# A change to a kernel

A Trainium2 kernel in raw Bass for eight cores. Each change is traced through the code before it is run; then its result is given, and at the end why.

## The inputs

From the reference program:

~~~python
D_MODEL = 1024
BATCH = 1
SEQ = 1024
DEPTH = 1
CHUNK = 64
N_META = 16
N_HEADS = 8
HEAD_DIM = 64
V_HEAD_DIM = 2 * HEAD_DIM
QK_COLS = N_HEADS * 2 * HEAD_DIM
ATTN_WIDTH = N_HEADS * V_HEAD_DIM
ROPE_DIMS = HEAD_DIM // 4
ROPE_THETA = 500000.0
Q_BLOCK = 128
NEG_INF = -1e30
CONV_WIDTH = D_MODEL
CONV_K = 31
SPLIT_IDX = [QK_COLS, 2 * QK_COLS, 2 * QK_COLS + ATTN_WIDTH,
             2 * QK_COLS + ATTN_WIDTH + 2 * CONV_WIDTH]
IN_COLS = 2 * QK_COLS + ATTN_WIDTH + 2 * CONV_WIDTH + 2 * D_MODEL
PEER_HEADS = 8
PEER_KEYS = 128
PEER_N = PEER_KEYS * PEER_KEYS
PEER_DKEY = 256
PEER_TOPK = 16
PEER_TOKEN_BLOCK = 128
LN_EPS = 1e-5
DEEPNORM_ALPHA = (2 * DEPTH) ** 0.25
DEEPNORM_BETA = (8 * DEPTH) ** -0.25
kernel_name = "hybrid_diffattn_conformer_peer_block"
~~~

The reference program's inputs, by name, type and shape, before any split over the cores:

~~~text
x: float32 [1, 1024, 1024]
meta: float32 [16, 1024]
ln_in_g: float32 [1024]
ln_in_b: float32 [1024]
w_in: float32 [1, 1024, 7168]
b_in: float32 [1, 7168]
lambda_q1: float32 [1, 64]
lambda_k1: float32 [1, 64]
lambda_q2: float32 [1, 64]
lambda_k2: float32 [1, 64]
subln_g: float32 [1, 128]
w_attn_proj: float32 [1, 1024, 1024]
dw_kernel: float32 [1, 31, 1024]
dw_bias: float32 [1, 1024]
conv_ln_g: float32 [1, 1024]
conv_ln_b: float32 [1, 1024]
w_conv_proj: float32 [1, 1024, 1024]
b_conv_proj: float32 [1, 1024]
w_out: float32 [1, 1024, 1024]
b_out: float32 [1, 1024]
ln1_g: float32 [1, 1024]
ln1_b: float32 [1, 1024]
peer_wq: float32 [1, 1024, 2048]
peer_subkeys: float32 [1, 8, 2, 128, 128]
peer_u: float32 [1, 16384, 1024]
peer_v: float32 [1, 16384, 1024]
ln2_g: float32 [1, 1024]
ln2_b: float32 [1, 1024]
~~~

## The kernel

This version passes the check below. Parts that the changes do not touch are left out, as marked.

~~~python
import math
import concourse.bass as bass
from concourse import mybir
F32 = mybir.dt.float32
F32R = mybir.dt.float32r
U32 = mybir.dt.uint32
ACT = mybir.ActivationFunctionType
ALU = mybir.AluOpType
AX = mybir.AxisListType
CORES = 8
P = 128
D = 1024
KD = D // P
T = 1024
M = 16
L = T + M
CHUNK = 64
HEADS = 8
HD = 64
ROT = HD // 8
TAPS = 31
PAD = TAPS - 1
# ... lines 23 to 25 left out
TILES = T // P + 1
BANK = 512
# ... lines 28 to 34 left out
META = PAD + T
# ... lines 36 to 64 left out
        self.raw, self.hi, self.lo, self.landed, self.made = [], [], [], [], []
# ... lines 66 to 80 left out
class Chain:
    def __init__(self, eng, sem):
        self.eng, self.sem, self.n = eng, sem, 0
    def mark(self, ins):
        ins.then_inc(self.sem, 1)
        self.n += 1
        return self.n
    def then(self, ins):
        self.eng.wait_ge(self.sem, self.mark(ins))
# ... lines 90 to 95 left out
def encoder_block(nc, A, out):
    def sem(name):
        return nc.alloc_semaphore(name=name)
    base = 16512
    def place(name, shape, at, dt=F32):
        return nc.alloc_sbuf_tensor_at(name, shape, dt, offset=base + at)
    KB = 1024
# ... lines 103 to 107 left out
    VA = KT + HALF * L * 4
    hT = place("hT", [P, 2, KD, COLS], X, F32R)
    hT_hi, hT_lo = hT[:, 0, :, :], hT[:, 1, :, :]
    kT = place("kT", [P, HALF, L], KT)
    v_sb = place("v_sb", [P, TILES, BANK], VA)
    W = VA + TILES * BANK * 4
    h_own = place("h_own", [P, D], W)
    UP = W + 4 * KB
    u_pad = place("u_pad", [P, KD, PAD + P], UP)
    YC = UP + KD * (PAD + P) * 4
    y_conv = place("y_conv", [P, KD, P], YC)
    MK = YC + 4 * KB
    kmask = place("kmask", [P, L], MK, F32R)
    PR = MK + L * 4
# ... lines 122 to 131 left out
    SM = QT + 6 * KB + 64
# ... lines 133 to 149 left out
    zT_hi, zT_lo = (x[:, :, 704:704 + P] for x in (hT_hi, hT_lo))
# ... lines 151 to 154 left out
    z = place("z", [P, KD, P], YC)
    o_sq = place("o_sq", [P, 2, HALF, P], YC)
# ... lines 157 to 167 left out
    h1T_hi = place("h1T_hi", [P, KD, P], TAIL + 4 * KB, F32R)
    h1T_lo = place("h1T_lo", [P, KD, P], TAIL + 8 * KB, F32R)
# ... lines 170 to 174 left out
    h1T = place("h1T", [P, KD, P], X + 44 * KB)
# ... lines 176 to 195 left out
    at = SM
    def small(name, shape, dt=F32):
        nonlocal at
        n = 4
        for x in shape[1:]:
            n *= x
        h = place(name, shape, at, dt)
        at += (n + 31) // 32 * 32
        return h
    cos_t = small("cos_t", [P, TILES, ROT])
    sin_t = small("sin_t", [P, TILES, ROT])
# ... lines 207 to 215 stand in the diff
    sub_g = small("sub_g", [P, 2])
    stats = small("stats", [P, 2, 6])
    mv = small("mv", [P, 2, 2])
    std = small("std", [P, 2, 2])
    negmax = small("negmax", [P, 2])
    sums = small("sums", [P, 2, 2])
    rr = small("rr", [P, 2, 2])
    o_ms = small("o_ms", [P, 5, HEADS])
    iota = small("iota", [P, KEYS])
    eps = small("eps", [P, 1])
    ln_sum = small("ln_sum", [P, 2, 3])
    PS = nc.alloc_psum_tensor("ps", [P, 8, BANK], F32)
    raw_in = [sem(f"raw_in{j}") for j in range(SLOTS)]
    hi_made, lo_made, used = sem("hi_made"), sem("lo_made"), sem("used")
    first_in, rope_in, mask_in, param_in = sem("first_in"), sem("rope_in"), sem("mask_in"), sem("param_in")
    qkb_in, vb_in = sem("qkb_in"), sem("vb_in")
    x_first = [sem("x_first0"), sem("x_first1")]
    x_in = [sem("x_in0"), sem("x_in1")]
    x_used, ln_var, ln_std, ln_xn = sem("x_used"), sem("ln_var"), sem("ln_std"), sem("ln_xn")
    ln_tr, ln_hi, ln_lo = sem("ln_tr"), sem("ln_hi"), sem("ln_lo")
    chain, act_chain, eps_set = sem("chain"), sem("act_chain"), sem("eps_set")
# ... lines 237 to 243 stand in the diff
    y_tr, y_ev, y_var, y_std, y_hat = (sem("y_" + x) for x in ("tr", "ev", "var", "std", "hat"))
    z_tr, z_s, z_hi, z_lo = (sem("z_" + x) for x in ("tr", "s", "hi", "lo"))
    tgb_in, cdb_in, ga_ev, ga_th = (sem(x) for x in ("tgb_in", "cdb_in", "ga_ev", "ga_th"))
    o_small, o_var, o_std, o_norm = (sem("o_" + x) for x in ("small", "var", "std", "norm"))
    o_biased = sem("o_biased")
    o_tr, o_hi, o_lo = (sem("o_" + x) for x in ("tr", "hi", "lo"))
    m_done, m_tr, m_hi, m_lo, m_late = (sem("m_" + x) for x in ("done", "tr", "hi", "lo", "late"))
    o_late = sem("o_late")
    ln1_in, r_var, r_std, h1_done = (sem(x) for x in ("ln1_in", "r_var", "r_std", "h1_done"))
    h_tr, h_hi, h_lo, h_all = (sem("h_" + x) for x in ("tr", "hi", "lo", "all"))
    sub_in = sem("sub_in")
    qy_ev, qy_tr, qy_tev, qy_s, qy_sev = (sem("qy_" + x) for x in ("ev", "tr", "tev", "s", "sev"))
    cv_found, cv_exp, picked, p_tr, p_ev = (sem(x) for x in ("cv_found", "cv_exp", "picked", "p_tr", "p_ev"))
    ge, g_mm, g_ev = (sem(x) for x in ("ge", "g_mm", "g_ev"))
    hot_dve, hot_act, hot_bare = (sem(x) for x in ("hot_dve", "hot_act", "hot_bare"))
    vt, cf_done, ch, cl = sem("vt"), sem("cf_done"), sem("ch"), sem("cl")
    ln2_in, f_first, f_var, f_std = (sem(x) for x in ("ln2_in", "f_first", "f_var", "f_std"))
    f_done, f_out = sem("f_done"), sem("f_out")
# ... lines 262 to 271 left out
    def hi(i):
        return part_slot[ring.hi[i]][:, :]
    def lo(i):
        return part_slot[ring.lo[i]][:, :]
# ... lines 276 to 281 left out
    W_AT = [(5, j * P) for j in range(4)] + [(6, P + j * P) for j in range(3)] + [(5, 0), (5, P)]
    W_RUNS = [(0, 4), (4, 3), (7, 2)]
    AHEAD = (2, 2)
    FILL = 7
    def fill_bank(g):
        return FILL if g < len(FILL_GROUPS) - 1 else 4
    def half_tiles(bank, f, n=P):
        return PS[:, bank, :].rearrange("p (k c) -> p k c", k=4)[:, :, 0:n]
    LN_ROWS = [P] * 8 + [PAD + M]
    def ln_cols(j):
# ... lines 292 to 297 stand in the diff
        return b % 3 != 2
    def batch_count(b):
        return len([x for x in range(b + 1) if scaled_by_act(x) == scaled_by_act(b)])
    def fused(x):
        return x % 8 in (3, 6)
# ... lines 303 to 306 left out
    def qkv_done(eng, half, u):
        first = qkv_first(half)
        if u == 0:
            eng.wait_ge(used, first + 4)
        elif u == TILES:
            eng.wait_ge(used, first + 8)
        elif u == 2 * TILES:
# ... lines 314 to 319 stand in the diff
        @block.sync
        def _(sp):
            sp.dma_start(xin[:, 0, :], A["x"][0]).then_inc(x_first[0], 16)
            for dst, src in ((ln_g[:, :], row(A["ln_in_g"])), (ln_b[:, :], row(A["ln_in_b"])),
                             (identity[:, :], A["identity"])):
                sp.dma_start(dst, src).then_inc(first_in, 16)
# ... lines 326 to 337 left out
            for f in range(2):
                w = slice(f * BANK, f * BANK + BANK)
# ... lines 340 to 343 left out
        def _(pool):
            for dst, src in ((cos_t[:, :, :], A["rope_cos"]), (sin_t[:, :, :], A["rope_sin"])):
                pool.dma_start(dst, src).then_inc(rope_in, 16)
            for j in range(2, TILES):
# ... lines 348 to 350 left out
                else:
                    pool.dma_start(xin[0:PAD + M, j % 2, :], A["halo_meta"]).then_inc(x_in[j % 2], 16)
                if j == 2:
                    pool.dma_start(qk_bias[:, :], row(A["qk_bias"][0])).then_inc(qkb_in, 16)
            for dst, src in ((mask_raw[:, :], A["kmask"]), (qsel_raw[:, :], A["qsel"])):
                pool.dma_start(dst, src).then_inc(mask_in, 16)
            for dst, src in ((chan[:, :, :], A["chan"]), (taps[:, :, :], A["taps"]), (hmask[:, :], A["hmask"]),
# ... lines 358 to 360 left out
                pool.dma_start(dst, src).then_inc(param_in, 16)
# ... lines 362 to 364 left out
            def bias_rows(dst, name, halves, count):
                for g, half_row in zip(halves, dst):
                    pool.dma_start(half_row[:, :], row(A[name][g * BANK:g * BANK + BANK])).then_inc(count, 16)
            bias_rows(tg, "gate_bias", range(4), tgb_in)
            for dst, name, count in ((cd, "b_conv_proj", cdb_in), (v_bias, "v_bias", vb_in), (out_bias, "b_out", ln1_in),
                                     (ln1_g, "ln1_g", ln1_in), (ln1_b, "ln1_b", ln1_in)):
                bias_rows(dst, name, range(2), count)
# ... lines 372 to 374 left out
        def _(pe):
            def three(dst, w_hi, w_lo, x_hi, x_lo, first, last):
# ... lines 377 to 379 left out
            def project(dst, x_hi, x_lo, first_chunk, quarters=range(4), halves=None):
                for q in quarters:
# ... lines 382 to 385 left out
                    for e in range(2):
                        k = 2 * q + e
                        w = slice(e * BANK, e * BANK + BANK)
                        ins = three(dst, x_hi[:, k, :], x_lo[:, k, :], hi(c)[:, w], lo(c)[:, w], k == 0, k == KD - 1)
                    ins.then_inc(used, 1)
            def whole(dst, xs, c, first, last):
                pe.wait_ge(raw_in[ring.raw[c]], ring.landed[c])
                for e in range(2):
                    ins = nc.tensor.matmul(dst, xs[e], raw(c)[:, e * BANK:e * BANK + BANK], start=first and e == 0,
                                           stop=last and e == 1)
                ins.then_inc(used, 1)
            def turn_half(src, f, banks, done, count):
                pe.wait_ge(done, f + 1)
                for k in range(4):
                    ins = nc.tensor.transpose(PS[:, banks[f], k * P:k * P + P],
                                              src[:, (4 * f + k) * P:(4 * f + k + 1) * P], identity[:, :])
                ins.then_inc(count, 1)
            def turn(src, banks, count):
                for f in range(2):
                    for k in range(4):
                        ins = nc.tensor.transpose(PS[:, banks[f], k * P:k * P + P],
                                                  src[:, (4 * f + k) * P:(4 * f + k + 1) * P], identity[:, :])
                    ins.then_inc(count, 1)
            def turn_ln(j):
                n = LN_ROWS[j]
                src = h_own[:, :] if j == 0 else xn[:, j % 2, :]
# ... lines 412 to 414 left out
                for f in range(2):
                    for k in range(4):
                        ins = nc.tensor.transpose(PS[:, ln_bank(f), k * P:k * P + n],
                                                  src[0:n, (4 * f + k) * P:(4 * f + k + 1) * P], identity[0:n, 0:n])
                    ins.then_inc(ln_tr, 1)
            pe.wait_ge(first_in, 48)
            def glu_piece(x):
# ... lines 422 to 426 left out
                both = PS[:, FILL, 0:2 * n].rearrange("p (s t) -> p s t", s=2)
                for k in range(KD):
                    w = slice(k * P, k * P + P)
                    if k == KD - 1:
                        nc.tensor.matmul(PS[:, FILL, 0:n], lo(c)[:, w], hT_hi[:, k, 0:n], start=False, stop=False)
                    ins = nc.tensor.matmul(both, hi(c)[:, w], hT[:, :, k, 0:n], start=k == 0, stop=k == KD - 1)
                    if k < KD - 1:
                        nc.tensor.matmul(PS[:, FILL, 0:n], lo(c)[:, w], hT_hi[:, k, 0:n], start=False, stop=False)
                ins.then_inc(used, 1)
            own_hi, own_lo = (x[:, :, OWN:OWN + P] for x in (hT_hi, hT_lo))
            def branch_piece(x):
                g, q = divmod(x, 4)
                conv = FILL_GROUPS[g][0] == "conv"
                if g == len(FILL_GROUPS) - 1:
                    pe.wait_ge(at_ex, 4 * HALF)
                elif g and q == 0:
                    pe.wait_ge(ga_ev, g)
                if conv and q == 0:
# ... lines 445 to 457 stand in the diff
                for q in range(4):
                    c = first + q
                    pe.wait_ge(lo_made, ring.made[c])
# ... lines 461 to 466 stand in the diff
                        ins.then_inc(used, 1)
                if not one:
                    ins.then_inc(pj, 1)
            def turn_qk(half, u):
                _, n = tile_cols(unit_tile(u))
                pe.wait_ge(qk_rope, half * 10 + u + 1)
                if u >= 2:
                    pe.wait_ge(tk_ev, half * 10 + u - 1)
# ... lines 475 to 477 left out
                ins.then_inc(tk, 1)
            def scores(half, h):
                g = half * HALF + h
                def run(m, i, at, last):
                    r = slice(m * HD, m * HD + HD)
                    c, n = KEY_RUNS[m][i]
                    if at == 0:
# ... lines 485 to 493 left out
                for i in range(2):
                    for at in range(2):
                        for m in range(2):
                            run(m, i, at, at_s if m == 0 and i == 1 and at == 1 else None)
# ... lines 498 to 500 left out
            def turn_weights(half, h, runs):
# ... lines 502 to 506 left out
                for b in runs:
# ... lines 508 to 510 left out
                    for j in range(j0, j0 + count):
                        n = P if j < TILES - 1 else M
                        bank, at = W_AT[j]
                        ins = nc.tensor.transpose(PS[0:n, bank, at:at + P], prob[:, 1, j * P:j * P + n],
                                                  identity[:, :])
                    ins.then_inc(at_tr, 1)
            def sum_values(half, h):
                g = half * HALF + h
                for j in range(TILES):
                    if j == 0:
                        pe.wait_ge(at_wt, 3 * g + 2)
                    elif j == W_RUNS[2][0]:
                        pe.wait_ge(at_wt, 3 * g + 3)
                    n = P if j < TILES - 1 else M
                    ins = nc.tensor.matmul(PS[:, 6, 0:P], wT[0:n, j, :], v_sb[0:n, j, h * P:h * P + P],
# ... lines 526 to 528 left out
            for half in range(2):
# ... lines 530 to 534 left out
                for u in range(2 * TILES + 1):
# ... lines 536 to 539 left out
                    qkv_unit(half, u)
                    if half == 1 and u == 2 * TILES - 1:
                        pe.wait_ge(conv_done, 2 * (TAPS - 1))
                        pe.wait_ge(at_oev, HALF)
                        pe.wait_ge(glu_copied, 2 * KD)
# ... lines 545 to 556 stand in the diff
                    turn(y_tok, (5, 6), z_tr)
                fill = branch_piece if half else glu_piece
                ahead = AHEAD[half]
                for x in range(ahead):
                    fill(x)
# ... lines 562 to 584 left out
            def early(dst, x_hi, x_lo, first_chunk, first, last):
                for e in range(2):
                    c = first_chunk + e
                    pe.wait_ge(lo_made, ring.made[c])
                    for y in range(2):
                        k, w = 2 * e + y, slice(y * BANK, y * BANK + BANK)
                        ins = three(dst, x_hi[:, k, :], x_lo[:, k, :], hi(c)[:, w], lo(c)[:, w], first and k == 0,
                                    last and k == 3)
                    ins.then_inc(used, 1)
            def late(dst, x, first_chunk, first, last):
                for e in range(2):
                    whole(dst, [x[:, 2 * e + y, :] for y in range(2)], first_chunk + e, first and e == 0, last and e == 1)
# ... lines 597 to 657 left out
            for i in range(C_V - C_U):
# ... lines 659 to 676 left out
                elif i >= COEFS and i - COEFS in (0, 2):
# ... lines 678 to 680 left out
            def second(i, f):
# ... lines 682 to 684 left out
                w = slice(f * BANK, f * BANK + BANK)
                return three(PS[:, 4 + f, :], c_hi[:, b % 2, j, :], c_lo[:, b % 2, j, :], hi(c)[:, w], lo(c)[:, w],
# ... lines 687 to 700 left out
        def _(act):
            made = 0
            def high(upto):
                nonlocal made
                for i in range(made, min(upto, CHUNKS)):
                    if i in WHOLE:
                        continue
# ... lines 708 to 710 left out
                    nc.scalar.activation(hi(i), raw(i), ACT.Copy).then_inc(hi_made, 1)
                made = max(made, min(upto, CHUNKS))
            c = Chain(act, act_chain)
            def ln_moments(j):
# ... lines 715 to 719 left out
                nc.scalar.activation(mv[0:n, u, 0:1], total, ACT.Copy, scale=1.0 / D)
                c.then(nc.scalar.activation(shift, total, ACT.Copy, scale=-1.0 / D))
                c.then(nc.scalar.activation(xn[0:n, u, :], xin[0:n, u, :], ACT.Square, bias=shift, accum_out=square))
                nc.scalar.activation(std[0:n, u, 1:2], square, ACT.Sqrt, bias=eps[0:n, :],
                                     scale=1.0 / D).then_inc(ln_std, 1)
            def root(j):
                act.wait_ge(ln_var, j + 1)
                n, u = LN_ROWS[j], j % 2
                nc.scalar.activation(std[0:n, u, 1:2], std[0:n, u, 0:1], ACT.Sqrt).then_inc(ln_std, 1)
            def high_ln(j):
# ... lines 730 to 737 stand in the diff
                    act.wait_ge(turned, f + 1)
                    nc.scalar.activation(dst[:, 4 * f:4 * f + 4, :], half_tiles(banks[f], f), ACT.Copy,
                                         scale=scale).then_inc(count, 1)
            def glu_out(j):
# ... lines 742 to 745 left out
            def tap_products(upto):
                nonlocal taken
                for x in range(taken, min(upto, 2 * TAPS)):
                    if fused(x):
                        continue
# ... lines 751 to 753 left out
                    for y in range(4):
                        j = 4 * q + y
                        src = u_pad[:, j, k:k + P]
                        if k == 0:
                            ins = nc.scalar.activation(y_conv[:, j, :], src, ACT.Identity, bias=chan[:, 2, j:j + 1],
                                                       scale=taps[:, j, 0:1])
                        else:
                            ins = nc.scalar.activation(prod[q][:, y, :], src, ACT.Copy, scale=taps[:, j, k:k + 1])
# ... lines 762 to 771 left out
            def qk_copy(half, u):
                c0, n = tile_cols(unit_tile(u))
                act.wait_ge(tk, half * 10 + u + 1)
                src = half_tiles(4 + u % 2, 0, n)
                if u == 0:
                    nc.scalar.activation(qT[:, :, :], src, ACT.Copy, scale=HD ** -0.5).then_inc(tk_ev, 1)
                else:
                    nc.scalar.activation(kT[:, :, c0 - OWN:c0 - OWN + n], src, ACT.Copy).then_inc(tk_ev, 1)
            def v_copy(half, u):
# ... lines 781 to 787 stand in the diff
                    act.wait_ge(at_mx, 2 * g + 2)
                    act.wait_ge(at_mix, g)
                    if g >= 2:
                        act.wait_ge(at_rr, g - 1)
                else:
                    act.wait_ge(at_tr, 3 * g)
                nc.scalar.activation(prob[:, m, :], S[m], ACT.Exp, bias=negmax[:, m:m + 1],
                                     accum_out=sums[:, g % 2, m:m + 1]).then_inc(at_ex, 1)
            def weights_copy(g, runs):
                for b in runs:
                    j0, count = W_RUNS[b]
                    act.wait_ge(at_tr, 3 * g + b + 1)
                    bank, at = W_AT[j0]
                    full = count if b < 2 else count - 1
                    ins = nc.scalar.activation(wT[:, j0:j0 + full, :].rearrange("p j t -> p (j t)"),
                                               PS[:, bank, at:at + full * P], ACT.Copy)
                    if b == 2:
                        bank, at = W_AT[TILES - 1]
                        ins = nc.scalar.activation(wT[0:M, TILES - 1, :], PS[0:M, bank, at:at + P], ACT.Copy)
# ... lines 807 to 816 left out
            for half in range(2):
# ... lines 818 to 822 left out
                for u in range(2 * TILES + 1):
# ... lines 824 to 835 left out
                    if half == 1 and u == 2 * TILES:
                        for f in range(2):
                            act.wait_ge(y_tr, f + 1)
                            nc.scalar.activation(y_tok[:, f * BANK:f * BANK + BANK], PS[:, 6 + f, :],
                                                 ACT.Copy).then_inc(y_ev, 1)
# ... lines 841 to 844 left out
                    elif u == TILES + 2:
                        act.wait_ge(mask_in, 32)
                        nc.scalar.activation(kmask[:, :], mask_raw[:, :], ACT.Copy).then_inc(mask_made, 1)
                        nc.scalar.activation(qsel[:, :], qsel_raw[:, :], ACT.Copy).then_inc(mask_made, 1)
# ... lines 849 to 858 left out
                if half:
                    for f in range(2):
                        act.wait_ge(z_tr, f + 1)
                        for k in range(4 * f, 4 * f + 4):
                            ins = nc.scalar.activation(z[:, k, :], PS[:, 5 + f, (k % 4) * P:(k % 4 + 1) * P], ACT.Silu,
                                                       bias=chan[:, 4, k:k + 1], scale=chan[:, 3, k:k + 1])
                        ins.then_inc(z_s, 1)
                for h in range(HALF):
# ... lines 867 to 880 left out
                    elif h == 0:
                        act.wait_ge(used, C_FILL)
                        for f in range(2):
                            act.wait_ge(z_s, f + 1)
                            nc.scalar.activation(zT_hi[:, 4 * f:4 * f + 4, :], z[:, 4 * f:4 * f + 4, :],
                                                 ACT.Copy).then_inc(z_hi, 1)
# ... lines 887 to 891 left out
                    nc.scalar.activation(o_all[:, g, :], PS[:, 6, 0:P], ACT.Copy, scale=rr[:, g % 2, 0:1]).then_inc(at_oev, 1)
# ... lines 893 to 901 left out
            nc.scalar.activation(oT_late[:, :, :], half_tiles(7, 1), ACT.Copy, scale=sub_g[:, 1:2]).then_inc(o_late, 1)
# ... lines 903 to 908 left out
            nc.scalar.activation(mT_late[:, :, :], half_tiles(3, 1), ACT.Copy, scale=0.5).then_inc(m_late, 1)
# ... lines 910 to 913 left out
            def query_copy(g):
# ... lines 915 to 917 left out
                nc.scalar.activation(q_tok[:, g % 2, :], PS[:, g % 2, :], ACT.Copy).then_inc(qy_ev, 1)
            def turned_copy(g):
# ... lines 920 to 922 left out
                nc.scalar.activation(qyT[:, g % 2, :, :], half_tiles(2 + g % 2, 0), ACT.Copy).then_inc(qy_tev, 1)
            def score_copy(g):
                act.wait_ge(qy_s, g + 1)
                nc.scalar.activation(s[:, 4 * g:4 * g + 4, :], half_tiles(4 + g % 2, 0), ACT.Copy).then_inc(qy_sev, 1)
            for g in range(4):
                high(C_QUERY + 4 * g + 8)
                if g == 0:
                    act.wait_ge(h_lo, 2)
                    nc.scalar.activation(h1T[:, :, :], PS[:, 6:8, :].rearrange("p f (k t) -> p (f k) t", t=P),
                                         ACT.Copy).then_inc(h_all, 1)
# ... lines 933 to 944 left out
            def gate_copy(b):
                act.wait_ge(g_mm, b + 1)
                t = BATCH * b
                nc.scalar.activation(gate_tab[:, :, t:t + BATCH], PS[:, b % 2, :].rearrange("p (t a) -> p a t", t=BATCH),
                                     ACT.Copy).then_inc(g_ev, 1)
            def high_coef(b):
# ... lines 951 to 953 left out
                nc.scalar.activation(c_hi[:, b % 2, :, :], gate_tab[:, 4 * b:4 * b + 4, :], ACT.Copy).then_inc(ch, 1)
            for i in range(C_V - C_U):
# ... lines 956 to 966 left out
                elif i == SEARCH + 24:
                    act.wait_ge(cv_found, 1)
                    nc.scalar.activation(pick[:, 2, :, :], pick[:, 2, :, :], ACT.Exp).then_inc(cv_exp, 1)
                elif i == PICKS:
                    act.wait_ge(p_tr, 1)
                    nc.scalar.activation(picks[:, :, :].rearrange("p j t -> p (j t)"), PS[:, 2, 0:3 * P],
                                         ACT.Copy).then_inc(p_ev, 1)
                elif i in (COEFS + 2, COEFS + 5):
# ... lines 975 to 986 left out
        def _(dve):
            c = Chain(dve, chain)
            made = 0
            def low(upto):
                nonlocal made
                for i in range(made, min(upto, CHUNKS)):
                    if i in WHOLE:
                        continue
                    dve.wait_ge(hi_made, ring.made[i])
                    nc.vector.tensor_tensor(lo(i), raw(i), hi(i).bitcast(F32),
                                            ALU.subtract).then_inc(lo_made, 1)
# ... lines 998 to 1002 left out
            def variance(n, u, count):
                c.then(nc.vector.bn_aggr(mv[0:n, u, :], stats[0:n, :, :].rearrange("p a b -> p (a b)")))
                nc.vector.tensor_scalar(std[0:n, u, 0:1], mv[0:n, u, 1:2], LN_EPS, None, ALU.add).then_inc(count, 1)
            def norm(j):
                n, u = LN_ROWS[j], j % 2
                dst = h_own[:, :] if j == 0 else xn[0:n, u, :]
# ... lines 1009 to 1015 left out
                nc.vector.scalar_tensor_tensor(dst, xin[0:n, u, :], mv[0:n, u, 0:1], ln_g[0:n, :], ALU.subtract,
# ... lines 1017 to 1019 left out
                dve.wait_ge(x_used, j + 1)
                nc.vector.scalar_tensor_tensor(dst, dst, std[0:n, u, 1:2], ln_b[0:n, :], ALU.mult,
                                               ALU.add).then_inc(ln_xn, 1)
            def low_ln(j):
# ... lines 1024 to 1032 stand in the diff
                    k = slice(4 * f, 4 * f + 4)
                    dve.wait_ge(high_made, f + 1)
                    nc.vector.scalar_tensor_tensor(dst[:, k, :], half_tiles(banks[f], f), scale,
                                                   high_part[:, k, :].bitcast(F32), ALU.mult,
                                                   ALU.subtract).then_inc(count, 1)
            def glu_add(x):
# ... lines 1039 to 1042 left out
                dst = (glu_a if value else glu_t)[:, j % 2, :]
# ... lines 1044 to 1048 left out
                nc.vector.scalar_tensor_tensor(dst, glu_parts[:, 0, :], chan[:, 1 - value, j:j + 1],
                                               glu_parts[:, 1, :], ALU.add, ALU.add).then_inc(glu_sum, 1)
            def glu_mix(j):
                dve.wait_ge(glu_ev, j + 1)
                dve.wait_ge(glu_sum, 2 * j + 2)
                nc.vector.scalar_tensor_tensor(u_pad[:, j, :], glu_t[:, j % 2, :], 1.0, glu_a[:, j % 2, :], ALU.add,
                                               ALU.mult).then_inc(u_done, 1)
            taken = 2
            def add_taps(upto):
                nonlocal taken
                for x in range(taken, min(upto, 2 * TAPS)):
# ... lines 1060 to 1062 left out
                    if fused(x):
                        for j in range(4 * q, 4 * q + 4):
                            ins = nc.vector.scalar_tensor_tensor(y_conv[:, j, :], u_pad[:, j, k:k + P],
                                                                 taps[:, j, k:k + 1], y_conv[:, j, :], ALU.mult,
                                                                 ALU.add)
                    else:
                        dve.wait_ge(tap_done, len([z for z in range(x + 1) if not fused(z)]))
                        y = y_conv[:, 4 * q:4 * q + 4, :]
                        ins = nc.vector.tensor_tensor(y, y, prod[q][:, :, :], ALU.add)
# ... lines 1072 to 1077 stand in the diff
            low(2)
            norm(1)
            low(4)
            def qk_out(half, u):
                t = unit_tile(u)
                _, n = tile_cols(t)
                done = half * 10 + u
                qkv_done(dve, half, u)
                if u >= 2:
# ... lines 1087 to 1093 stand in the diff
                r1, r2 = xm[:, :, 0:ROT], xm[:, :, ROT:2 * ROT]
                cs, sn = (y[0:n, t, :].unsqueeze(1).to_broadcast([n, 8, ROT]) for y in (cos_t, sin_t))
                for j, (a, b) in enumerate(((r1, cs), (r2, sn), (r2, cs), (r1, sn))):
                    ins = nc.vector.tensor_tensor(rot[0:n, j, :, :], a, b, ALU.mult)
                c.then(ins)
                nc.vector.tensor_tensor(r1, rot[0:n, 0, :, :], rot[0:n, 1, :, :], ALU.subtract)
                nc.vector.tensor_tensor(r2, rot[0:n, 2, :, :], rot[0:n, 3, :, :], ALU.add).then_inc(qk_rope, 1)
# ... lines 1101 to 1105 left out
            def mix(half, h):
# ... lines 1107 to 1114 left out
                nc.vector.scalar_tensor_tensor(prob[:, 1, :], prob[:, 1, :], rr[:, g % 2, 1:2], prob[:, 0, :],
                                               ALU.mult, ALU.add).then_inc(at_mix, 1)
            def branch_add(x):
                kind, g = FILL_GROUPS[x]
                dst = tg[g] if kind == "gate" else cd[g]
# ... lines 1120 to 1122 left out
                nc.vector.tensor_tensor(dst[:, :], PS[:, fill_bank(x), :], dst[:, :], ALU.add).then_inc(ga_ev, 1)
            def mean_squares(f):
                hs = slice(f * HALF, f * HALF + HALF)
# ... lines 1126 to 1128 left out
                nc.vector.scalar_tensor_tensor(o2, v_bias[f][:, :], lam[:, 4:5], o2, ALU.mult,
                                               ALU.add).then_inc(o_biased, 1)
# ... lines 1131 to 1133 left out
                nc.vector.tensor_reduce(o_ms[:, 0, hs], o_sq[:, 0, :, :], AX.X, ALU.add)
                dve.wait_ge(o_small, f + 1)
                c.then(nc.vector.tensor_reduce(o_ms[:, 3, hs], o_sq[:, 1, :, :], AX.X, ALU.add))
            for half in range(2):
                first = qkv_first(half)
                fill = C_FILL if half else C_GLU
                if half == 1:
                    dve.wait_ge(u_done, KD)
                    nc.vector.tensor_tensor(u_pad[:, :, 0:PAD], u_pad[:, :, 0:PAD],
                                            hmask[:, :].unsqueeze(1).to_broadcast([P, KD, PAD]),
# ... lines 1144 to 1149 left out
                for u in range(2 * TILES + 1):
# ... lines 1151 to 1164 left out
                    if half == 1 and u == 2 * TILES:
# ... lines 1166 to 1169 left out
                        nc.vector.tensor_scalar(y_tok[:, :], y_tok[:, :], mv[:, 0, 0:1], std[:, 0, 1:2], ALU.subtract,
                                                ALU.mult).then_inc(y_hat, 1)
                if half == 0:
                    dve.wait_ge(param_in, 9 * 16)
                    c.then(nc.vector.tensor_tensor(lamp[:, :, :], lamv[:, 0:4:2, :], lamv[:, 1:4:2, :], ALU.mult))
                    nc.vector.tensor_reduce(lam[:, 0:2], lamp[:, :, :], AX.X, ALU.add).then_inc(lam_sum, 1)
                    nc.vector.tensor_scalar(taps[:, :, :], taps[:, :, :], 0.5, None, ALU.mult).then_inc(halved, 1)
                    nc.vector.tensor_scalar(sub_g[:, 1:2], sub_g[:, 0:1], 1.0 - LAM_INIT, None, ALU.mult)
                    dve.wait_ge(lam_exp, 1)
                    c.then(nc.vector.tensor_tensor(lam[:, 2:3], lam[:, 0:1], lam[:, 1:2], ALU.subtract))
# ... lines 1180 to 1185 stand in the diff
                low(fill + 3)
                if half == 0:
                    glu_add(1)
                low(fill + 4)
                mix(half, 0)
                for h in range(HALF):
# ... lines 1192 to 1202 left out
                    if half == 1 and h == 0:
                        for f in range(2):
                            k = slice(4 * f, 4 * f + 4)
                            dve.wait_ge(z_hi, f + 1)
                            nc.vector.tensor_tensor(zT_lo[:, k, :], z[:, k, :], zT_hi[:, k, :].bitcast(F32),
                                                    ALU.subtract).then_inc(z_lo, 1)
                    if half == 1 and h == 1:
                        mean_squares(0)
                    if half == 1 and h == 2:
                        dve.wait_ge(ln1_in, 96)
                        for f in range(2):
                            w = slice(f * BANK, f * BANK + BANK)
                            nc.vector.scalar_tensor_tensor(h_own[:, w], h_own[:, w], ALPHA, out_bias[f][:, :], ALU.mult,
                                                           ALU.add).then_inc(halved, 1)
# ... lines 1217 to 1228 left out
            nc.vector.tensor_scalar(o_ms[:, 0, :], o_ms[:, 0, :], 1.0 / P, LN_EPS, ALU.mult, ALU.add)
            c.then(nc.vector.tensor_scalar(o_ms[:, 4, :], o_ms[:, 2, :], -1.0, 1.0, ALU.mult, ALU.add))
            nc.vector.scalar_tensor_tensor(o_ms[:, 1, :], o_ms[:, 3, :], 1.0 / P, o_ms[:, 2, :], ALU.mult, ALU.mult)
            c.then(nc.vector.tensor_tensor(o_ms[:, 0, :], o_ms[:, 0, :], o_ms[:, 4, :], ALU.mult))
            nc.vector.tensor_tensor(o_ms[:, 1, :], o_ms[:, 1, :], o_ms[:, 0, :], ALU.add).then_inc(o_var, 1)
            c.then(nc.vector.scalar_tensor_tensor(o_ms[:, 4, :], o_ms[:, 2, :], 2.0 ** -70, o_ms[:, 4, :], ALU.mult,
                                                  ALU.add))
# ... lines 1236 to 1255 left out
            for f in range(2):
# ... lines 1257 to 1260 left out
                nc.vector.tensor_tensor(merged[:, w], merged[:, w], cd[f][:, :], ALU.add).then_inc(m_done, 1)
# ... lines 1262 to 1275 left out
            for f in range(2):
# ... lines 1277 to 1282 left out
                nc.vector.scalar_tensor_tensor(h1[:, w], res[:, w], std[:, 0, 1:2], ln1_b[f][:, :], ALU.mult,
                                               ALU.add).then_inc(h1_done, 1)
# ... lines 1285 to 1304 left out
            def search(x):
# ... lines 1306 to 1327 left out
                elif x == 21:
                    nc.vector.tensor_tensor(pick[:, 2, :, :], cv[:, :, :], cv[:, :, 0:1].to_broadcast([P, HEADS, K]),
                                            ALU.subtract).then_inc(cv_found, 1)
# ... lines 1331 to 1369 left out
            def coef(b):
                dve.wait_ge(vt, b + 1)
                g4 = gate_tab[:, 4 * b:4 * b + 4, :]
                nc.vector.tensor_tensor(g4, half_tiles(2 + b % 2, 0), g4, ALU.mult).then_inc(cf_done, 1)
            def low_coef(b):
                dve.wait_ge(ch, b + 1)
                nc.vector.tensor_tensor(c_lo[:, b % 2, :, :], gate_tab[:, 4 * b:4 * b + 4, :],
                                        c_hi[:, b % 2, :, :].bitcast(F32), ALU.subtract).then_inc(cl, 1)
# ... lines 1378 to 1411 left out
            for f in range(2):
# ... lines 1413 to 1418 left out
                nc.vector.scalar_tensor_tensor(final[:, w], final[:, w], std[:, 0, 1:2], ln2_b[:, w], ALU.mult,
                                               ALU.add).then_inc(f_done, 1)
# ... lines 1421 to 1437 left out
    for half in range(2):
# ... lines 1439 to 1475 left out
        before = flat[core * P - PAD:core * P] if core else np.concatenate([meta[:PAD - M], meta])
# ... lines 1477 to 1504 left out
~~~

## The check

Each version is built for the chip and then run in the instruction-level simulator with its race detector on. The run must end, and the outputs must be finite and agree with the reference within bounds. A version can fail by a data race, a semaphore race, a deadlock, NaN or inf, wrong values, a read of memory that it has not written, or a refusal by the build. The simulator fills memory that was never written with NaN and refuses most reads of bytes that still belong to an earlier tile.

## Change 1, to the kernel above

~~~diff
--- before.py
+++ after.py
@@ -207,9 +207,12 @@
     taps = small("taps", [P, KD, TAPS])
     hmask = small("hmask", [P, PAD])
     lamv = small("lamv", [P, 4, HD])
-    lamp = small("lamp", [P, 2, HD])
     qsel = small("qsel", [P, P], F32R)
-    qsel_raw = small("qsel_raw", [P, P])
+    metaT_at = at
+    metaT = small("metaT", [P, KD, 3 * M], F32R)
+    meta_gap = place("meta_gap", [P, KD, 3 * M], metaT_at)
+    lamp = place("lamp", [P, 2, HD], PR + 4 * KB)
+    qsel_raw = place("qsel_raw", [P, P], YC + 3200)
     at = TAIL + 13 * KB + 512
     chan = small("chan", [P, 5, KD])
     lam = small("lam", [P, 6])
@@ -237,7 +240,7 @@
     halved, mask_made, lam_sum, lam_exp = sem("halved"), sem("mask_made"), sem("lam_sum"), sem("lam_exp")
     glu_copied, glu_sum, glu_ev, u_done, u_masked = sem("glu_copied"), sem("glu_sum"), sem("glu_ev"), sem("u_done"), sem("u_masked")
     tap_done, conv_done = sem("tap_done"), sem("conv_done")
-    pj, qk_ev, qk_rope, tk, tk_ev, v_ev = (sem(x) for x in ("pj", "qk_ev", "qk_rope", "tk", "tk_ev", "v_ev"))
+    pj, qk_ev, qk_rope, tk, tk_ev, v_ev, v_meta = (sem(x) for x in ("pj", "qk_ev", "qk_rope", "tk", "tk_ev", "v_ev", "v_meta"))
     at_s, at_mx, at_ex, at_rr, at_mix = (sem("at_" + x) for x in ("s", "mx", "ex", "rr", "mix"))
     at_rest = sem("at_rest")
     at_tr, at_wt, at_o, at_oev = (sem("at_" + x) for x in ("tr", "wt", "o", "oev"))
@@ -292,6 +295,8 @@
         if j < TILES - 1:
             return [(0, P, OWN + j * P)]
         return [(0, PAD, 0), (PAD, M, META)]
+    def meta_part(j, c0):
+        return j == TILES - 1 and c0 == META
     def ln_bank(f):
         return 6 + f
     def scaled_by_act(b):
@@ -314,6 +319,8 @@
             eng.wait_ge(used, first + 12)
         else:
             eng.wait_ge(pj, half * 16 + (u if u < TILES else u - 1))
+    def unit_bank(u):
+        return 5 if u == 2 * TILES else u % 4
     def unit_tile(u):
         return 0 if u == 0 else (u - 1) % TILES
     with nc.Block() as block:
@@ -445,13 +452,23 @@
                     pe.wait_ge(z_lo, 2)
                 project(PS[:, fill_bank(g), :], zT_hi if conv else own_hi, zT_lo if conv else own_lo, C_FILL + 4 * g,
                         [q])
+            def stacked(bank, k, w_hi, w_lo):
+                both, high_rows = metaT[:, k, :], metaT[:, k, 0:M]
+                if k == KD - 1:
+                    nc.tensor.matmul(PS[0:M, bank, :], high_rows, w_lo, start=False, stop=False)
+                ins = nc.tensor.matmul(PS[0:3 * M, bank, :], both, w_hi, start=k == 0, stop=k == KD - 1)
+                if k < KD - 1:
+                    ins = nc.tensor.matmul(PS[0:M, bank, :], high_rows, w_lo, start=False, stop=False)
+                return ins
             def qkv_unit(half, u):
                 t = unit_tile(u)
                 c0, n = tile_cols(t)
-                bank = u % 4
+                bank = unit_bank(u)
                 first = qkv_first(half) + (0 if u == 0 else 4 if u <= TILES else 8)
                 one = u in (0, TILES, 2 * TILES)
-                if u >= 4 + 10:
+                if u == 2 * TILES:
+                    pe.wait_ge(tk_ev, (half + 1) * 10)
+                elif u >= 4 + 10:
                     pe.wait_ge(v_ev, half * TILES + u - 13)
                 elif u >= 4:
                     pe.wait_ge(qk_ev, half * 10 + u - 3)
@@ -461,6 +478,9 @@
                     for e in range(2):
                         k = 2 * q + e
                         w = slice(e * BANK, e * BANK + BANK)
+                        if t == TILES - 1:
+                            ins = stacked(bank, k, hi(c)[:, w], lo(c)[:, w])
+                            continue
                         ins = three(PS[0:n, bank, :], hT_hi[:, k, c0:c0 + n], hT_lo[:, k, c0:c0 + n],
                                     hi(c)[:, w], lo(c)[:, w], k == 0, k == KD - 1)
                     if one:
@@ -545,12 +565,12 @@
                         turn(y_conv[:, :, :].rearrange("p k t -> p (k t)"), (6, 7), y_tr)
                     if 1 <= u <= 10:
                         turn_qk(half, u - 1)
-                pe.wait_ge(v_ev, (half + 1) * TILES)
-                pe.wait_ge(tk_ev, (half + 1) * 10)
+                pe.wait_ge(v_ev, (half + 1) * TILES - 1)
                 if half == 0:
                     pe.wait_ge(ln_lo, 2 * TILES)
                     pe.wait_ge(mask_made, 2)
                 scores(half, 0)
+                pe.wait_ge(v_ev, (half + 1) * TILES)
                 if half == 1:
                     pe.wait_ge(y_ev, 2)
                     pe.wait_ge(y_hat, 1)
@@ -730,8 +750,8 @@
                 for f in range(2):
                     act.wait_ge(ln_tr, 2 * j + f + 1)
                     for r0, n, c0 in ln_cols(j):
-                        ins = nc.scalar.activation(hT_hi[:, 4 * f:4 * f + 4, c0:c0 + n],
-                                                   half_tiles(ln_bank(f), f)[:, :, r0:r0 + n], ACT.Copy)
+                        dst = metaT[:, 4 * f:4 * f + 4, 0:M] if meta_part(j, c0) else hT_hi[:, 4 * f:4 * f + 4, c0:c0 + n]
+                        ins = nc.scalar.activation(dst, half_tiles(ln_bank(f), f)[:, :, r0:r0 + n], ACT.Copy)
                     ins.then_inc(ln_hi, 1)
             def high_turned(dst, banks, turned, count, scale=1.0, halves=range(2)):
                 for f in halves:
@@ -781,7 +801,8 @@
                 t = unit_tile(u)
                 _, n = tile_cols(t)
                 qkv_done(act, half, u)
-                nc.scalar.activation(v_sb[0:n, t, :], PS[0:n, u % 4, :], ACT.Copy).then_inc(v_ev, 1)
+                nc.scalar.activation(v_sb[0:n, t, :], PS[0:n, unit_bank(u), :],
+                                     ACT.Copy).then_inc(v_meta if t == TILES - 1 else v_ev, 1)
             def exp_map(half, h, m):
                 g = half * HALF + h
                 if m == 0:
@@ -1024,9 +1045,12 @@
                 for f in range(2):
                     dve.wait_ge(ln_hi, 2 * j + f + 1)
                     for r0, n, c0 in ln_cols(j):
-                        ins = nc.vector.tensor_tensor(hT_lo[:, 4 * f:4 * f + 4, c0:c0 + n],
-                                                      half_tiles(ln_bank(f), f)[:, :, r0:r0 + n],
-                                                      hT_hi[:, 4 * f:4 * f + 4, c0:c0 + n].bitcast(F32), ALU.subtract)
+                        ks = slice(4 * f, 4 * f + 4)
+                        src, dst = hT_hi[:, ks, c0:c0 + n], hT_lo[:, ks, c0:c0 + n]
+                        if meta_part(j, c0):
+                            src, dst = metaT[:, ks, 0:M], metaT[:, ks, 2 * M:3 * M]
+                        ins = nc.vector.tensor_tensor(dst, half_tiles(ln_bank(f), f)[:, :, r0:r0 + n],
+                                                      src.bitcast(F32), ALU.subtract)
                     ins.then_inc(ln_lo, 1)
             def low_turned(dst, high_part, banks, high_made, count, scale, halves=range(2)):
                 for f in halves:
@@ -1072,6 +1096,7 @@
                     ins.then_inc(conv_done, 1)
                 taken = max(taken, min(upto, 2 * TAPS))
             nc.vector.memset(eps[:, :], LN_EPS).then_inc(eps_set, 1)
+            nc.vector.memset(meta_gap[:, :, M:2 * M], 0.0)
             norm(0)
             low(1)
             low_ln(0)
@@ -1087,7 +1112,11 @@
                     dve.wait_ge(tk, done - 1)
                 bias = qk_bias[0:n, (0 if u == 0 else BANK):(BANK if u == 0 else D)]
                 x = k_tok[0:n, u % 2, :]
-                nc.vector.tensor_tensor(x, PS[0:n, u % 4, :], bias, ALU.add).then_inc(qk_ev, 1)
+                if t == TILES - 1:
+                    c.then(nc.vector.tensor_tensor(x, PS[0:n, u % 4, :], bias, ALU.add))
+                    nc.vector.tensor_tensor(x, PS[2 * M:3 * M, u % 4, :], x, ALU.add).then_inc(qk_ev, 1)
+                else:
+                    nc.vector.tensor_tensor(x, PS[0:n, u % 4, :], bias, ALU.add).then_inc(qk_ev, 1)
                 dve.wait_ge(qk_ev, done + 1)
                 dve.wait_ge(qk_rope, done)
                 xm = x.rearrange("p (x d) -> p x d", d=HD)
@@ -1180,6 +1209,9 @@
                     c.then(nc.vector.tensor_scalar(lam[:, 3:4], lam[:, 2:3], LAM_INIT, None, ALU.add))
                     nc.vector.tensor_scalar(lam[:, 5:6], lam[:, 3:4], -1.0, None, ALU.mult)
                     c.then(nc.vector.tensor_scalar(lam[:, 4:5], lam[:, 3:4], -1.0, 1.0, ALU.mult, ALU.add))
+                dve.wait_ge(v_meta, half + 1)
+                v_rest = v_sb[0:M, TILES - 1, :]
+                nc.vector.tensor_tensor(v_rest, PS[2 * M:3 * M, unit_bank(2 * TILES), :], v_rest, ALU.add).then_inc(v_ev, 1)
                 maxima(half, 0)
                 if half == 0:
                     glu_add(0)
~~~

### Trace

1. Hunks in order.
- Placement: `lamp` moves to `PR + 4 * KB`, `qsel_raw` to `YC + 3200`. New `metaT` [128, 8, 48] F32R, with the F32 alias `meta_gap` at the same address.
- New semaphore `v_meta`. New helpers `meta_part` and `unit_bank` (unit 18 goes to bank 5).
- `stacked` and `qkv_unit`: the meta tile's three products become two matmuls per k; unit 18 waits on `tk_ev`.
- PE after the unit loop: waits `v_ev` one lower, then the full count after `scores(half, 0)`; the `tk_ev` wait moves into unit 18.
- `high_ln`/`low_ln`: meta columns go to `metaT`. `v_copy`: new bank, and the meta tile increments `v_meta`.
- DVE: memset of the gap, a second add in `qk_out`, and a `v_rest` add that increments `v_ev`.

2. Space. `metaT` is 8*48*4 = 1536 bytes. `lamp` and `qsel_raw` give back 512 each, so later `small` tensors shift by 512 bytes. The end of that region against its neighbour depends on offsets left out; the total cannot be formed.

3. `lamp` at PR+4096..4608. Which printed access could cross it? `prob` is used as [P, 2, L], and if it lies at PR these bytes are in it. DVE writes `lamp` in half 0 after the unit loop and reads it into `lam[:, 0:2]`, then runs `maxima(0, 0)`. ACT's first `prob` write waits `act.wait_ge(at_mx, 2 * g + 2)`, which `maxima` on DVE must produce, after the `lamp` read in a FIFO queue with `c.then` waits between. Map 1 follows map 0 on ACT. That pair is closed. Other early tenants of PR are in left-out lines.

4. `qsel_raw` at YC+3200..3712, inside `y_conv`'s 4096 bytes. It is DMAed by Pool and read by ACT in `elif u == TILES + 2` after `mask_in` 32. ACT writes the first `y_conv` products itself; tap products come from `u_pad`, whose halo is masked by DVE only in half 1. The qsel read precedes them on ACT. Whether anything else occupies those bytes before the DMA is left out.

5. Who writes `metaT`? Columns 0..15: `high_ln(8)`, since `ln_cols(8)` gives (0,30,0) and (30,16,1054), and META = 30+1024 = 1054. Columns 32..47: `low_ln(8)`, from the same PSUM rows 30..45 minus `metaT[:, ks, 0:M].bitcast(F32)`, after `ln_hi` 2*8+f+1. Columns 16..31: the memset through `meta_gap`, at the same base address.
The memset has no increment of its own, but it precedes `low_ln(8)`, which increments `ln_lo`, on DVE's strict FIFO, with many waited instructions between. An `ln_lo` wait before unit 9 would cover it; that line is left out, but it is the same one that ordered the tile's old high and low parts. The alias keeps the memset F32, with value zero, which rounding cannot change. All 48 columns are written.

6. Does anything else still read the old meta columns of `hT`? `glu_piece` reads from column 0 for n columns, `own_hi` from OWN for 128, and `zT` from 704 to 831. Only `three` in `qkv_unit` used the tile's `c0` as data, and tile 8 now takes `continue`. `qk_copy` uses `c0` as a `kT` position only. Closed.

7. Matmul arithmetic. k=0: `both` with start writes PSUM rows 0..47, then high*w_lo adds to rows 0..15. k=1..6: both without start. k=7: high*w_lo first, then `both` with stop. Rows 0..15 hold hi*hi + hi*lo, and rows 32..47 hold lo*hi. The Trainium skill's PSUM page says `first_mm` clears the bank on the quadrants written, here 0 and 1, and a later matmul adds where bits are set; the 16-row matmul touches quadrant 0 only, with its bits already set. Each output is 512 columns, one bank. The three products match `three`.

8. `used` counts. Units 9 and 18 are both `one`. For each q, e=1 gives k=1, 3, 5, 7; `ins` is the low matmul for the first three and `both` for 7, the last issued each time. The increments remain four per unit.

9. K tile, u=9, bank 1, n=16. DVE first does x = PS[0:16] + bias under `c.then`, then x = PS[32:48] + x, then `qk_ev`. The read-after-write has its wait. One PSUM input and one SBUF input is legal; PSUM starts at partition 32 and SBUF at 0, so no pair of SBUF inputs lies in different quadrants. The bank is released only after both reads. Closed.

10. V tile, u=18, bank 5. The last user is `turn_qk` for u=9: 4 + 9%2 = 5. `pe.wait_ge(tk_ev, (half + 1) * 10)` waits for ACT's copy of it. Transpose 9 was issued at loop u=10, so ACT can reach its copy without unit 18. In half 1 the y transposes at u=17 use banks 6 and 7. No overlap.

11. V evacuation. ACT copies PS[0:16, 5] and increments `v_meta`; DVE waits `v_meta` half+1, then adds PS[32:48, 5]. Different engines, but ordered, so there is no bank collision. `v_rest` reads and writes the same AP elementwise. PE reuses bank 5 in `turn(y_tok, (5, 6), z_tr)` or the weight transposes only after `v_ev` (half+1)*9, which DVE gives after its read. `sum_values` reads tile 8 after that same wait.

12. `v_ev` now has two producers. Half 0: ACT units 10..17 give 1..8, then DVE gives 9. Can DVE's increment fill in for an ACT one? No: `v_meta` comes from ACT after all eight, and DVE waits for it. PE then waits 9 before any half 1 unit, so ACT's half 1 increments 10..17 follow DVE's 9. PE waits in units 14..17 are 1..4 and 10..13, all ACT values. Then 17 and 18. No ambiguity on the printed lines; other waits on `v_ev`, if any, are left out.

13. Does `scores` start too early? It formerly waited `v_ev` 9, now 8, which covers units 10..17 and thus banks 0..3. Bank 4's last turned key is covered by `tk_ev` 10 in unit 18. Two score maps of 1040 columns take 2080, reaching into bank 4, if packed from bank 0; bank 5 would then be untouched. The exact `S` views are left out.

14. Cycles. DVE waits `v_meta`, needing ACT's unit 18 copy, needing PE's unit 18, needing `tk_ev`, which comes earlier. PE runs `scores` and then waits `v_ev`; DVE increments it before `maxima`, so it never waits on later PE work. In half 1, DVE's u=18 work waits first on `y_ev`, whose PE source is u=17, before unit 18. No cycle appears.

15. Weighing: the arithmetic, counts, bank reuse and operand legality close. The riskiest new access is the reuse of bank 5 across PE, ACT and DVE, closed by `v_meta` and the second `v_ev` wait. What remains is the placement of `lamp`, `qsel_raw` and the 512-byte shift against tenants left out, where a race could hide. The forecast is a pass, with a data race through an alias as the next possibility.

Verdict before the run: it passes the check (chance of passing: 69 in 100).

### Result

The version read memory that it had not written, or went out of bounds.

~~~text
RuntimeError: Attempt to read data for sbuf tensor metaT_180 (id: 137) accessed memory that's potentially conflicting with
  - meta_gap_181 (line 101, 
~~~

## Trying a fix

The message names the tensor read, metaT_180 (id 137), and the tensor it conflicts with, meta_gap_181. Line 101 belongs to meta_gap's entry and is the return inside place; the rest is cut off. The change allocates meta_gap at metaT_at, so both names cover the same 1536 bytes. The memset writes columns 16 to 31 as meta_gap, while high_ln and low_ln write the others as metaT. The two-product matmul in stacked reads metaT[:, k, :], all 48 columns, and meets bytes that belong to meta_gap. Ordering does not help, because ownership goes by tensor. The gap must be written through metaT. low_ln suits: subtracting the finite high columns from themselves gives zero as an F32R output, in an instruction form already used there. A bitcast memset would leave an F32 writer behind an F32R operand.

~~~diff
--- before.py
+++ after.py
@@ -209,7 +209,5 @@
     lamv = small("lamv", [P, 4, HD])
     qsel = small("qsel", [P, P], F32R)
-    metaT_at = at
     metaT = small("metaT", [P, KD, 3 * M], F32R)
-    meta_gap = place("meta_gap", [P, KD, 3 * M], metaT_at)
     lamp = place("lamp", [P, 2, HD], PR + 4 * KB)
     qsel_raw = place("qsel_raw", [P, P], YC + 3200)
@@ -1050,4 +1048,6 @@
                         if meta_part(j, c0):
                             src, dst = metaT[:, ks, 0:M], metaT[:, ks, 2 * M:3 * M]
+                            nc.vector.tensor_tensor(metaT[:, ks, M:2 * M], src.bitcast(F32), src.bitcast(F32),
+                                                    ALU.subtract)
                         ins = nc.vector.tensor_tensor(dst, half_tiles(ln_bank(f), f)[:, :, r0:r0 + n],
                                                       src.bitcast(F32), ALU.subtract)
@@ -1097,5 +1097,4 @@
                 taken = max(taken, min(upto, 2 * TAPS))
             nc.vector.memset(eps[:, :], LN_EPS).then_inc(eps_set, 1)
-            nc.vector.memset(meta_gap[:, :, M:2 * M], 0.0)
             norm(0)
             low(1)
~~~

Every byte of metaT now has metaT as its last writer when the matmul reads it. The new subtraction follows the ln_hi wait that covers its source and precedes, in the same queue, the instruction that increments ln_lo, so the matmul's ordering and all counts stand. No space is added. The remaining risk is a fault hidden behind this one: lamp at PR + 4 * KB or qsel_raw at YC + 3200 may meet a tenant among the left-out lines. Chance of passing: 73 in 100.

The patched version passed the check.

The run confirms that one name for every byte of `metaT` satisfies the check; it was not run on a chip. The gap gets the same zeros, so only the check's complaint goes. One memset becomes two subtractions that need finite high columns. A bitcast memset through `metaT` at the old place would also keep one name for every byte: zero needs no rounding, so the objection to an F32 writer is unproven. The message names no reading instruction; `stacked` is likely.

## Why change 1 failed

The rule is in the check's text: most reads are refused when their bytes still belong to an earlier tile. Whether their value is right does not enter into it. Before the change the meta columns were written by `high_ln` and `low_ln` and read by `three` under the same names, `hT_hi` and `hT_lo`, both views of `hT`.

On a chip the bytes would be the same zeros, written on the same VectorE queue before later increments from that engine, so on the printed lines only the checker objects. Not run on a chip.

The trace in hindsight. Step 5 went wrong. It said "Columns 16..31: the memset through `meta_gap`, at the same base address" and closed with "All 48 columns are written". It assumed that bytes written through one tensor count as written for another at the same offset. The step had the address, the columns and the order right; asking under which name each of the three column ranges was written would have shown the fault.

The last step named "a data race through an alias" but looked only at `lamp`, `qsel_raw` and the 512 bytes of growth, all of which the patched version keeps, and ranked the bank 5 reuse as the riskiest access. That reuse also stays in the patched version and passed there.

Two smaller statements were also false, though neither caused the failure. Step 2 said that "later `small` tensors shift by 512 bytes", but the diff's context sets `at = TAIL + 13 * KB + 512` before `chan`, so `chan` and the tensors after it do not move; it is the end of the region before that line that grows by 512 bytes. Step 5 spoke of "PSUM rows 30..45", but `half_tiles(ln_bank(f), f)[:, :, r0:r0 + n]` takes columns 30 to 45 of each transposed piece.

To carry over. When a change fills part of a tensor through a second tensor placed at the same offset, check that every byte a later read covers was last written under the name being read; a `bitcast` view of the same tensor keeps the name, a second placement does not.
